# A change to a kernel

A Trainium2 kernel in raw Bass. Each change is traced through the code before it is run; then its result is given, and at the end why.

## The inputs

From the reference program:

~~~python
D_MODEL = 1024
BATCH = 1
SEQ = 512
DEPTH = 2
CHUNK = 64
HEAD_DIM = 64
GROUP_WIDTH = D_MODEL // 4
N_HEADS = GROUP_WIDTH // HEAD_DIM
ROPE_THETA = 10000.0
NEG_INF = -1e30
A_PREV_CHUNKS = 8
REL_CLIP = 128
MLA_NOPE_DIM = HEAD_DIM
MLA_ROPE_DIM = HEAD_DIM // 2
MLA_V_DIM = HEAD_DIM
MLA_Q_RANK = 192
MLA_KV_RANK = 128
Q_BLOCK = 128
SWA_WINDOW = 128
SWA_PREV_CHUNKS = SWA_WINDOW // CHUNK
SWA_KV_HEADS = 2
MEM_LEN = 256
MEM_HEADS = 4
SPLIT_WIDTHS = (
    GROUP_WIDTH, GROUP_WIDTH, GROUP_WIDTH, GROUP_WIDTH,
    MLA_Q_RANK, MLA_KV_RANK, MLA_ROPE_DIM, GROUP_WIDTH,
    GROUP_WIDTH, SWA_KV_HEADS * HEAD_DIM, SWA_KV_HEADS * HEAD_DIM, GROUP_WIDTH,
    GROUP_WIDTH, GROUP_WIDTH,
)
PROJ_WIDTH = sum(SPLIT_WIDTHS)
MIX_WIDTH = D_MODEL
FOURIER_WIDTH = MIX_WIDTH // 2
N_HEADS_2 = (MIX_WIDTH - FOURIER_WIDTH) // HEAD_DIM
N_KV_HEADS = 2
KV_GROUP = N_HEADS_2 // N_KV_HEADS
WINDOW = 128
BLOCK = 128
D_FF = 2816
CONV_WIDTH = 3
EPS = 1e-6
def setup_inputs(seed=0):
    out = dict(first_inputs(seed))
    for name, value in second_inputs(seed + 1).items():
        if name != "x":
            out[name + "_2"] = value
    return out
def setup_inputs(seed=0):
    import zlib
    import numpy as np
    out = dict(_drawn_inputs(seed))
    spreads = {}
    factors = {'rel_bias': 5.623,
     'mla_q_norm': 8.0,
     'w_uq': 2.736,
     'mla_kv_norm': 8.0,
     'swa_sinks': 8.0,
     'norm1_2': 3.302,
     'b_fourier_2': 3.193,
     'q_norm_2': 7.105,
     'k_norm_2': 7.786,
     'sink_2': 8.0,
     'g_fourier_out_2': 6.106,
     'g_attn_out_2': 5.27,
     'norm2_2': 5.481,
     'conv_b_2': 5.363}
    for name, (base, spread) in spreads.items():
        noise = np.random.default_rng([zlib.crc32(name.encode()), seed]).standard_normal(out[name].shape)
        drawn = base * np.exp(spread * noise) if base else spread * noise
        out[name] = __import__('jax').numpy.asarray(drawn.astype(out[name].dtype))
    for name, factor in factors.items():
        out[name] = (out[name] * factor).astype(out[name].dtype)
    return out
~~~

## The kernel

This version passes the check below. Parts that the changes do not touch are left out, as marked.

~~~python
from contextlib import ExitStack
import numpy as np
import concourse.bass as bass
from concourse import mybir
ALU = mybir.AluOpType
ACT = mybir.ActivationFunctionType
AX = mybir.AxisListType
F32 = mybir.dt.float32
F32R = mybir.dt.float32r
I32 = mybir.dt.int32
P = 128
DEPTH = 2
TOK = 512
DM = 1024
KD = DM // P
TT = TOK // P
HD = 64
# ... lines 18 to 30 left out
RING = 4
# ... lines 32 to 37 left out
def b1_chunk(l, k):
    return 2 * k if l == 0 and k < 2 else l * B1_CHUNKS + 2 + k
def b2_chunk(l, k):
    return B2_FIRST + l * B2_CHUNKS + k
def segments():
# ... lines 43 to 46 left out
    for l in range(DEPTH):
        if l:
# ... lines 49 to 52 left out
            segs.append((b2_chunk(l, 8), 4, SLOT, "mixed", row + 8, True, PIECES))
        c = b2_chunk(l, 12)
# ... lines 55 to 62 left out
W_IN_TILES = ["aq0", "aq1", "ak0", "ak1", "av0", "av1", "ag0", "ag1", "mq0", "mq1", "mg0", "mg1",
              "bkv", "bq0", "bq1", "ck", "cq0", "cq1", "cv", None, None, None, "cg0", "cg1", "bg0", "bg1"]
# ... lines 65 to 67 left out
def fourier_units(l):
    units = []
    for n in range(2, 2 * TT):
        units += [[], [("u", l, n % TT, n // TT)]]
    units += [[], [("A", l, 1, 0)]] + [[("A", l, cs, i)] for cs, i in ((0, 0), (1, 1), (0, 1))]
    units += [[("pq", l, n)] for n in range(5)]
    for o in range(4):
        units += [[("yP", l, o)], [("yQ", l, o)]]
    return units
def b1_units(l):
    units = []
    for t in ("bkv", "bq0", "bq1", "ck"):
        units += [[], [], [], [("w", l, t)]]
    units += [[("lat_ms", l)]] + [[], [], [], [("w", l, "cq0")]]
    units += [[("lat_q", l), ("lat_kv", l)]] + [[], [], [], [("w", l, "cq1")]] + [[], [], [], [("w", l, "cv")]]
# ... lines 83 to 88 stand in the diff
        units += [[]] * 7 + [[("w", l, t)]]
    return units
def units_in_step(block, t):
    return 3 if block == 1 and t < 4 else 2
def ring_plan():
    plan, uses, at, places = {}, [0] * 8, [0], [0]
    def take(*names, banks=range(RING)):
        for name in names:
            b = banks[at[0] % len(banks)]
            take_on(b, name)
            at[0] += 1
# ... lines 100 to 105 left out
    def interleave(pairs, units, block):
        n, left = 0, list(units)
        for t in range(len(pairs) + 2):
            if t < len(pairs):
                for it in pairs[t]:
                    plan[("S", it["n"])] = (None, pair_bank(it), uses[pair_bank(it)])
            if t >= 2 and (t - 2) % TT == TT - 1:
                take_on(n % 2, ("bc", pairs[t - 2][0]["o"]))
                n += 1
            if 1 <= t <= len(pairs):
                for it in pairs[t - 1]:
# ... lines 117 to 122 left out
    for l in range(DEPTH):
        for s in range(2):
            take(*[("w", l, t) for t in W_IN_TILES[2 * s:2 * s + 2]])
            if l == 0:
                take(*[(("mk", "mv")[s], l, t) for t in range(2)])
        take(*[("w", l, t) for t in W_IN_TILES[4:AHEAD]], ("tv", l, "av0"), ("tv", l, "av1"))
        interleave(pairs_block1(l), b1_units(l), 1)
        take(*[("wout", l, t) for t in range(KD)])
        ahead = l + 1 < DEPTH
        take(*[("mk", l + 1, 0)] * ahead, ("mean", l), ("mean_bc", l), *[("mk", l + 1, 1), ("mv", l + 1, 0)] * ahead, ("var", l), ("ln_bc", l),
             *[("mv", l + 1, 1)] * ahead)
    for l in range(DEPTH):
        take(("q", l, 0), ("q", l, 1))
        take_on(4, ("ms", 2 * l))
# ... lines 137 to 143 stand in the diff
        take(*[("wo", l, t) for t in range(KD)])
        for h, (f0, nf) in enumerate(HALVES):
            for f in range(f0, f0 + nf):
                take(("gate", l, f))
                if f == 1:
                    take_on(5, ("inv_bc", 2 * l + 1))
                take(("val", l, f))
                if f == 0:
                    take_on(4, ("ms", 2 * l + 1))
            take(*[("down", l, h, t) for t in range(KD)])
# ... lines 154 to 190 left out
def build(nc, dram, out):
# ... lines 192 to 194 left out
    with ctx:
# ... lines 196 to 210 left out
        probs = place("probs", [P, 3, TOK], F32)
        probs_t = place("probs_t", [P, 2, TOK], F32)
        tmp = place("tmp", [P, 4, TOK], F32)
        pos_i = place("pos_i", [P, TOK], I32, at[0] - 4 * TOK * 4)
        ident = place("ident", [P, P], F32)
# ... lines 216 to 230 left out
        rtok = place("rtok", [P, 8], F32)
# ... lines 232 to 241 left out
        qb, kb, vb = place1("qb", [P, 4, TOK]), place1("kb", [P, 4, TOK]), place1("vb", [P, TT, 256])
        qc, kc, vc = place1("qc", [P, 2, TOK]), place1("kc", [P, TOK]), place1("vc", [P, TT, P])
        qm = place1("qm", [P, 2, TOK])
        raw = place1("raw", [P, 3, TOK])
# ... lines 246 to 261 left out
        q2, k2, v2 = place1("q2", [P, 4, TOK]), place1("k2", [P, TOK]), place1("v2", [P, TT, P])
# ... lines 263 to 274 left out
        banks = [ctx.enter_context(nc.psum_tensor(f"ring{i}", [P, 512], F32)) for i in range(RING)]
        s_bank = [ctx.enter_context(nc.psum_tensor(f"scores{i}", [P, 512], F32)) for i in range(2)]
        o_bank = [ctx.enter_context(nc.psum_tensor(f"outs{i}", [P, 512], F32)) for i in range(2)]
        banks += s_bank + o_bank
        sems = {}
        def S(name):
            if name not in sems:
                sems[name] = ctx.enter_context(nc.semaphore(name))
            return sems[name]
        class Chain:
            def __init__(self, eng, name):
                self.eng, self.sem, self.n, self.i, self.per = eng, S(name), 0, None, 0
            def step(self, ins):
                self.n += 1
                ins.then_inc(self.sem, 1)
                self.eng.wait_ge(self.sem, self.n if self.i is None else self.i * self.per + self.n)
# ... lines 291 to 298 left out
        def wait_full(eng, name, i=None, per=0):
            v = ring[name][0] + 1
            eng.wait_ge(S("ring_full"), v if i is None else i * per + v)
        def freed(name):
            return S(f"ring_freed{ring[name][1]}")
        def wait_taken(eng, name, i=None, per=0):
            v = ring[name][2] + 1
            eng.wait_ge(freed(name), v if i is None else i * per + v)
# ... lines 307 to 310 left out
        def q_of(it):
            b, t, lo = it["branch"], it["pair"], 64 * it["par"]
            cols = slice(it["qt"] * P, it["qt"] * P + P)
            if b == "B":
                return qb[0:96, it["h"], cols]
            return {"A": qa, "C": qc, "M": qm, "W": q2}[b][lo:lo + 64, t, cols]
        def k_of(it, l):
# ... lines 318 to 324 left out
            return {"C": kc, "W": k2}[b][lo:lo + 64, cols]
        def v_of(it, l, j):
            b, h, kt = it["branch"], it["h"], it["k0"] + j
            if b == "M":
                return vm[:, kt, h * 64:h * 64 + 64]
            if b in "AB":
# ... lines 331 to 337 stand in the diff
                    for k in range(2):
# ... lines 339 to 345 stand in the diff
                            c = c0 + k + s
                            body(c % 2, lambda a, c=c: i * 2 + (c + a), i * 2 + (row + k + s),
                                 lambda a, c=c: i + (c // 2 + a), width, kind, True, by_act, pieces)
                for r in range(k + 2 * pairs, n):
                    c = c0 + r
# ... lines 351 to 356 stand in the diff
                sp.dma_start(w_stage[:, slot, 0:width], dram[kind][row]).then_inc(S(f"w_landed{slot}"), 16)
                if not reuse and slot == 0:
# ... lines 359 to 364 stand in the diff
                for dst, key in ((ident, "ident"), (ones, "ones")):
                    sp.dma_start(dst[:, :], dram[key]).then_inc(S("const_loaded"), 16)
# ... lines 367 to 373 stand in the diff
            def split(slot, chunk, row, use, width, kind, reuse, by_act, pieces):
                if not by_act:
                    pool.wait_ge(S(f"w_landed{slot}"), use(0) * 16 + 16)
                    if reuse:
                        pool.wait_ge(S("w_used"), chunk(-1))
                    for n in range(pieces):
                        cols = slice(n * width // pieces, (n + 1) * width // pieces)
                        ins = nc.gpsimd.tensor_tensor(w_hi[:, slot, cols], w_stage[:, slot, cols],
                                                      one_row[:, 0:1].to_broadcast([P, width // pieces]), ALU.mult)
                    ins.then_inc(S("w_hi_done"), 1)
                if not reuse and slot == 0:
                    return
                source = w_stage[:, slot, :]
                if by_act == "fold":
                    source, width = w_fold, 2 * FOLD_COLS
                    pool.wait_ge(S(f"w_landed{slot}"), use(0) * 16 + 16)
                    for n in range(pieces):
# ... lines 391 to 393 left out
                        ins = nc.gpsimd.tensor_tensor(w_fold[:, mirrored if 2 * n >= pieces else cols], w_stage[:, slot, cols],
                                                      w_stage[:, slot, mirrored], ALU.subtract if 2 * n >= pieces else ALU.add)
                    ins.then_inc(S("w_folded"), 1)
                pool.wait_ge(S("w_hi_done"), chunk(1))
                if not reuse:
                    pool.wait_ge(S("w_split"), 1)
                for n in range(pieces):
                    cols = slice(n * width // pieces, (n + 1) * width // pieces)
                    ins = nc.gpsimd.tensor_tensor(w_lo[:, slot, cols], source[:, cols], w_hi[:, slot, cols].bitcast(F32), ALU.subtract)
                ins.then_inc(S("w_split"), 1)
            stream_loop(pool, split)
        @block.tensor
        def _(pe):
# ... lines 407 to 410 left out
            def mm(o, lhs, rhs, start, stop, last=False):
                ins = nc.tensor.matmul(o, lhs, rhs, start=start, stop=stop, skip_group_check=True)
                if last:
                    ins.then_inc(S("ring_full"), 1)
                elif used[0]:
                    ins.then_inc(S("w_used"), 1)
                    used[0] = False
                return ins
            def r3(o, lh, ll, rh, rl, start, stop, last=False):
                mm(o, ll, rh, start, False)
                mm(o, lh, rl, False, False)
                mm(o, lh, rh, False, stop, last)
            def acquire(name, i=None, per=0):
                v = ring[name][2]
                if v > 0:
                    pe.wait_ge(freed(name), v if i is None else i * per + v)
# ... lines 427 to 439 stand in the diff
                       k == 0, k == KD - 1, k == KD - 1)
            def attention(pairs, l, block, between):
                N = len(pairs)
                for t in range(N + 2):
                    if t < N:
                        it = pairs[t][0]
                        if t == 0 or it["branch"] != pairs[t - 1][0]["branch"]:
                            operands_ready(it, l)
                        for it in pairs[t]:
                            nc.tensor.matmul(acquire(("S", it["n"]))[:, 0:it["nb"] * P], q_of(it), k_of(it, l),
                                             start=True, stop=True, skip_group_check=True).then_inc(S("scores_ready"), 1)
                    if t >= 2:
                        pair = pairs[t - 2]
# ... lines 453 to 459 left out
                        for j in range(it["nb"]):
                            for it in pair:
                                lo = 64 * it["par"]
                                ins = nc.tensor.matmul(o_bank[it["o"] % 2][lo:lo + 64, it["qt"] * P:it["qt"] * P + P], v_of(it, l, j),
                                                       probs_t[:, it["par"], j * P:j * P + P], start=(j == 0), stop=(j == it["nb"] - 1),
                                                       skip_group_check=True)
                                if j == it["nb"] - 1:
                                    ins.then_inc(S("pv_done"), 1)
                    if 1 <= t <= N:
                        for it in pairs[t - 1]:
                            pe.wait_ge(S("exp_done"), it["n"] + 1)
                            o = acquire(("T", it["n"]))
                            for j in range(it["nb"]):
                                ins = nc.tensor.transpose(o[:, j * P:j * P + P], probs[:, it["n"] % 3, j * P:j * P + P], ident[:, :])
                            ins.then_inc(S("ring_full"), 1)
# ... lines 475 to 478 left out
            def spread_heads(o):
                pe.wait_ge(S("inv_ready"), o + 1)
                b = acquire(("bc", o))
                for qt in range(TT):
                    for par in range(2):
                        c = 4 * par + qt
                        ins = nc.tensor.matmul(b[64 * par:64 * par + 64, qt * P:qt * P + P], row_inv[:, o % 2, c:c + 1].to_broadcast([P, HD]),
                                               ident[:, :], start=True, stop=True, skip_group_check=True)
                ins.then_inc(S("ring_full"), 1)
            def operands_ready(it, l):
                if it["branch"] == "W":
                    wait_taken(pe, ("k_bc", l))
                    wait_taken(pe, ("tv2", l))
# ... lines 492 to 497 left out
                if it["branch"] == "C":
                    wait_taken(pe, ("tv", l, "cv"))
                    pe.wait_ge(S("rope_done"), 11 * l + 7)
                if it["branch"] == "B":
                    for name in [("uk", l, h) for h in range(4)] + [("uv", l, t) for t in range(TT)] + [("uq", l, h) for h in range(4)]:
                        wait_taken(pe, name)
                    pe.wait_ge(S("rope_done"), 11 * l + 11)
            def mean(name, col, tiles, ready, first=True, last=True):
                o = acquire(name) if first else bank(name)
                for k, x in enumerate(tiles):
                    ready(k)
                    rows = x.shape[0]
                    for t in range(TT):
                        ins = nc.tensor.matmul(o[:, col + t:col + t + 1], x[:, t * P:t * P + P], ones[0:rows, 0:1],
                                               start=(first and k == 0 and t == 0), stop=(k == len(tiles) - 1), skip_group_check=True)
                if last:
                    ins.then_inc(S("ring_full"), 1)
            def spread(name, r, col):
                o = acquire(name)
                for t in range(TT):
                    ins = nc.tensor.transpose(o[:, t * P:t * P + P], r[:, col + t:col + t + 1].to_broadcast([P, P]), ident[:, :])
                ins.then_inc(S("ring_full"), 1)
            def after(name, first):
                return lambda k: pe.wait_ge(S(name), first + k + 1)
            def transpose_all(name, source, x):
                wait_taken(pe, source)
                o = acquire(name)
                for j in range(TT):
                    ins = nc.tensor.transpose(o[:, j * P:j * P + P], x[:, j * P:j * P + P], ident[:, :])
                ins.then_inc(S("ring_full"), 1)
            def later_projections(l, c0):
# ... lines 529 to 549 left out
                yield from tile("cq0", 4, c, lambda k: slice(k * 256, k * 256 + P))
                pe.wait_ge(S("lat_inv"), l + 1)
                spread(("lat_q", l), rtok, 0)
                spread(("lat_kv", l), rtok, 4)
                yield
                yield from tile("cq1", 4, c, lambda k: slice(k * 256 + P, k * 256 + 2 * P))
# ... lines 556 to 561 left out
                for h in range(4):
                    o = acquire(("uk", l, h))
# ... lines 564 to 567 left out
                transpose_all(("tv", l, "cv"), ("w", l, "cv"), qb[:, 2, :])
                yield
                for t in range(TT):
                    o = acquire(("uv", l, t))
# ... lines 572 to 574 left out
                    if t % 2 == 1:
                        yield
                for h in range(4):
                    o = acquire(("uq", l, h))
                    w = slice(h * 96, h * 96 + 96)
                    w1 = slice(384 + h * 96, 384 + h * 96 + 96)
                    r3(o[0:96, :], w_hi[:, c % 2, w], w_lo[:, c % 2, w], lat_h[:, 0, :], lat_l[:, 0, :], True, False)
# ... lines 582 to 587 stand in the diff
                o = acquire(("u", l, t, ch))
                for k in range(KD):
                    if halves and k == KD // 2:
                        yield
                    r3(o[:, 0:256], xh[:, k, t * P:t * P + P], xl[:, k, t * P:t * P + P],
                       w_hi[:, c % 2, k * 256:k * 256 + 256], w_lo[:, c % 2, k * 256:k * 256 + 256],
                       k == 0, k == KD - 1, k == KD - 1)
            def fourier(l, c0):
                for n in range(2, 2 * TT):
                    if n == TT:
                        begin_chunk(c0 + 4)
                    yield from u_tile(l, c0 + 3 + n // TT, n % TT, n // TT, halves=True)
# ... lines 600 to 604 left out
                def sequence_transform(cs, i, last=True):
                    pe.wait_ge(S("u_split"), 2 * TT * l + TT * (i + 1))
                    o = acquire(("A", l, cs, i))
# ... lines 608 to 673 left out
            for l in range(DEPTH):
# ... lines 675 to 684 left out
                with pe.Fori(0, AHEAD // 4 - 1) as i:
                    for s in range(2, 4):
                        begin_chunk(i * 2 + (c0 + s))
                        for t in range(2):
                            proj(("w", l, W_IN_TILES[2 * s + t]), (c0 + s) % 2, t, i, 1)
                pe.wait_ge(S("const_loaded"), 16 * 4)
                for t in range(2):
                    transpose_all(("tv", l, f"av{t}"), ("w", l, f"av{t}"), qb[:, t, :])
                attention(PAIRS[l], l, 1, later_projections(l, c0))
                c = c0 + 13
                with pe.Fori(0, 2) as i:
                    for s in range(2):
                        begin_chunk(i * 2 + (c + s))
                        for t in range(2):
                            o = acquire(("wout", l, 2 * s + t), i, 1)
# ... lines 700 to 709 left out
                spread(("mean_bc", l), stat, 0)
                if ahead:
                    memory(l + 1, 0, 1)
                    memory(l + 1, 1, 0)
                mean(("var", l), 0, [g[:, k, :] for k in range(0, KD, 2)], after("centred_sum", KD // 2 * l))
                pe.wait_ge(S("ln_inv"), l + 1)
                spread(("ln_bc", l), rtok, 0)
                if ahead:
# ... lines 718 to 742 stand in the diff
                for t in (0, 1, 2, 3, 4):
# ... lines 744 to 749 stand in the diff
                    o = acquire(("hmt", l))
                    for j in range(TT):
                        ins = nc.tensor.transpose(o[:, j * P:j * P + P], probs[:, 0, j * P:j * P + P], ident[:, :])
                    ins.then_inc(S("ring_full"), 1)
                begin_chunk(c0 + 3)
                for _ in u_tile(l, c0 + 3, 0, 0):
                    pass
# ... lines 757 to 760 left out
                o = acquire(("k_bc", l))
                for j in range(TT):
                    for h in range(2):
                        ins = nc.tensor.matmul(o[h * HD:h * HD + HD, j * P:j * P + P], head_inv[:, 4, j, h:h + 1].to_broadcast([P, HD]),
                                               ident[:, :], start=True, stop=True, skip_group_check=True)
                ins.then_inc(S("ring_full"), 1)
# ... lines 767 to 770 left out
                spread(("yf_bc", l), rtok, 0)
                spread(("ya_bc", l), rtok, 4)
# ... lines 773 to 785 left out
                for h, (f0, nf) in enumerate(HALVES):
                    first = 0
                    if h == 0:
# ... lines 789 to 794 left out
                        proj(("gate", l, 1), (c + 1) % 2, 0)
                        pe.wait_ge(S("norm_inv"), 2 * l + 2)
                        spread(("inv_bc", 2 * l + 1), rtok, 0)
                        proj(("val", l, 1), (c + 1) % 2, 1)
                    with pe.Fori(0, (nf - first) // 2) as i:
                        for s in range(2):
                            f = f0 + first + s
                            begin_chunk(i * 2 + (c + first + s))
                            proj(("gate", l, f), (c + first + s) % 2, 0, i, 1)
                            proj(("val", l, f), (c + first + s) % 2, 1, i, 1)
                    c += nf
                    pe.wait_ge(S("act_split"), FT * l + f0 + nf - 2)
                    with pe.Fori(0, 2) as i:
                        for s in range(4):
                            begin_chunk(i * 4 + (c + s))
                            o = acquire(("down", l, h, s), i, 1)
# ... lines 811 to 815 left out
                                   k == 0, k == nf - 1, k == nf - 1)
                    c += KD
        @block.scalar
        def _(act):
            A = nc.scalar.activation
            chain = Chain(act, "act_chain")
            def load(dst, src, name):
# ... lines 823 to 832 stand in the diff
                first, last = (0, width) if half is None else (half * width // 2, (half + 1) * width // 2)
                source = w_stage[:, c % 2, :] if folded is None else w_fold
                if half != 1:
                    if folded is None:
                        act.wait_ge(S(f"w_landed{c % 2}"), c // 2 * 16 + 16)
                    else:
# ... lines 839 to 841 left out
                ins = A(w_hi[:, c % 2, first:last], source[:, first:last], ACT.Copy)
                if half != 0:
                    ins.then_inc(S("w_hi_done"), 1)
# ... lines 845 to 858 left out
            def take_memory(l, half, t):
                name = (("mk", "mv")[half], l, t)
                wait_full(act, name)
                A((km, vm)[half][:, t, :], bank(name)[:, 0:MEM], ACT.Copy).then_inc(freed(name), 1)
# ... lines 863 to 896 left out
            def evac(name, dst, func=ACT.Copy, rows=slice(0, P), cols=slice(0, TOK), **kw):
                wait_full(act, name)
                A(dst, bank(name)[rows, cols], func, **kw).then_inc(freed(name), 1)
            for l in range(DEPTH):
                def w(t):
                    return ("w", l, t)
# ... lines 903 to 929 left out
                for t in range(2):
                    evac(w(f"mg{t}"), g[:, 6 + t, :], ACT.Silu)
                def token_major(name, dst):
                    wait_full(act, name)
                    A(dst, bank(name)[:, :].rearrange("p (j c) -> p j c", j=TT), ACT.Copy).then_inc(freed(name), 1)
                for t in range(2):
                    token_major(("tv", l, f"av{t}"), va[:, :, t * P:t * P + P])
                def later_projections():
                    slot = [0]
                    def until(n):
                        while slot[0] < n:
                            slot[0] += 1
                            yield
                    def round_halves(n, c):
                        for half in range(2):
                            yield from until(n + half)
                            round_chunk(c, half=half)
                    for n, k, name, rows, sq_rows in ((3, 2, "bkv", P, P), (7, 0, "bq0", P, P), (11, 1, "bq1", 96, 64)):
                        if name != "bq0":
                            yield from round_halves(n - 3, b1_chunk(l, 7 if name == "bkv" else 8))
                        yield from until(n)
                        wait_full(act, w(name))
                        chain.step(A(raw[0:rows, k, :], bank(w(name))[0:rows, :], ACT.Copy))
                        A(tmp[0:sq_rows, k, :], bank(w(name))[0:sq_rows, :], ACT.Square).then_inc(freed(w(name)), 1)
                    yield from until(15)
                    evac(w("ck"), kc[:, :])
                    yield from until(16)
                    round_chunk(b1_chunk(l, 9), half=0)
                    wait_full(act, ("lat_ms", l))
                    chain.step(A(stat[:, 0:4], bank(("lat_ms", l))[:, 0:4], ACT.Sqrt, bias=V("eps6"), scale=1024.0 / 192))
# ... lines 960 to 973 stand in the diff
                        act.wait_ge(S("lat_normed"), 3 * l + k + 1)
                        A(lat_h[0:rows, j, :], raw[0:rows, j, :], ACT.Copy).then_inc(S("lat_hi"), 1)
                    yield from until(25)
# ... lines 977 to 984 stand in the diff
                    evac(w("cv"), qb[:, 2, :])
                    for n in range(2):
                        yield from until(30 + n)
                        round_chunk(b1_chunk(l, 11), half=n)
                        for h in (2 * n, 2 * n + 1):
                            evac(("uk", l, h), kb[0:64, h, :], rows=slice(0, 64))
                    yield from until(32)
                    token_major(("tv", l, "cv"), vc[:, :, :])
                    for n in range(2):
                        yield from until(33 + n)
                        for t in (2 * n, 2 * n + 1):
                            evac(("uv", l, t), vb[:, t, :], cols=slice(0, 256))
                    for n in range(2):
# ... lines 998 to 1021 stand in the diff
                if ahead:
                    load(mem_f[:, :, :], dram["mem"], "mem_loaded")
                    load_bias(l + 1)
                round_chunk(b1_chunk(l, 14))
                round_chunk(b1_chunk(l, 15))
                if ahead:
                    split_memory(l + 1)
                round_chunk(b1_chunk(l, 16))
                if ahead:
                    for half in range(2):
                        round_chunk(mem_chunk(l + 1, half))
                    take_memory(l + 1, 0, 0)
                else:
                    act.wait_ge(S("rope_done"), 11 * DEPTH)
                    load(cos64[:, :], dram["cos_w"], "tables_loaded")
                    load(sin64[:, :], dram["sin_w"], "tables_loaded")
                    load(head_ones[:, :], dram["head_ones"], "tables_loaded")
# ... lines 1039 to 1041 left out
                if ahead:
                    take_memory(l + 1, 0, 1)
                    round_chunk(b1_chunk(l + 1, 0))
                    take_memory(l + 1, 1, 0)
                evac(("var", l), stat[:, 4:8], ACT.Sqrt, cols=slice(0, 4), bias=V("eps5"))
# ... lines 1047 to 1053 left out
                if ahead:
                    take_memory(l + 1, 1, 1)
                    round_chunk(b1_chunk(l + 1, 1))
# ... lines 1057 to 1059 left out
            for l in range(DEPTH):
                def norm_std(name, n=4, scale=1.0):
                    wait_full(act, name)
                    A(stat[:, 0:n], bank(name)[:, 0:n], ACT.Sqrt, bias=V("eps6"), scale=scale).then_inc(freed(name), 1)
                norm_std(("ms", 2 * l))
                for t in range(5):
                    name = ("q", l, t) if t < 4 else ("k", l)
                    wait_full(act, name)
# ... lines 1068 to 1082 stand in the diff
                def u_side(n):
                    name = ("u", l, n % TT, n // TT)
                    wait_full(act, name)
                    A(eo[:, n % 2, 0, :], bank(name)[:, P:2 * P], ACT.Copy, scale=rtok[:, n % TT:n % TT + 1]).then_inc(S("u_side"), 1)
                def parts(tile, n):
                    return tile[:, n % TT, :].rearrange("p (s c) -> p s c", s=2)[:, :, n // TT * P:n // TT * P + P]
                def u_hi(n):
# ... lines 1090 to 1093 left out
                round_chunk(b2_chunk(l, 4))
                def fourier():
                    for n in range(2, 2 * TT):
                        if n == 2:
                            u_hi(0)
                        if n in (4, 5):
                            round_chunk(b2_chunk(l, 5), half=n - 4)
# ... lines 1101 to 1106 left out
                    round_chunk(b2_chunk(l, 6))
# ... lines 1108 to 1113 left out
                    for n in range(5):
                        name, rows = ("pq", l, n), slice(0, P if n < 4 else 1)
                        wait_full(act, name)
                        A(pq_h[rows, n, :], bank(name)[rows, 0:SEQF], ACT.Copy).then_inc(S("pq_hi"), 1)
# ... lines 1118 to 1209 left out
        def _(dve):
# ... lines 1211 to 1261 left out
            def rope(swapped, x, rows, cosine, sine, outs, sem):
                v.tensor_tensor(swapped, swapped, sine[rows, :], ALU.mult).then_inc(S("sine_part"), 1)
# ... lines 1264 to 1266 left out
                for dst in outs:
                    v.tensor_tensor(dst, x, swapped, ALU.add).then_inc(S(sem), 1)
# ... lines 1269 to 1335 left out
            def x_lo(k, gain=None):
                dve.wait_ge(S("x_hi"), KD * x_stage[0] + k + 1)
                if gain is None:
                    ins = v.tensor_tensor(xl[:, k, :], xt[:, k, :], xh[:, k, :].bitcast(F32), ALU.subtract)
                else:
                    ins = v.scalar_tensor_tensor(out=xl[:, k, :], in0=xt[:, k, :], scalar=V(gain, k), in1=xh[:, k, :].bitcast(F32),
                                                 op0=ALU.mult, op1=ALU.subtract)
                ins.then_inc(S("x_split"), 1)
                if k == KD - 1:
                    x_stage[0] += 1
            for l in range(DEPTH):
# ... lines 1347 to 1351 left out
                def later_projections():
                    slot = [0]
                    def until(n):
                        while slot[0] < n:
                            slot[0] += 1
                            yield
                    yield from until(16)
                    wait_taken(dve, ("lat_ms", l))
                    v.reciprocal(rtok[:, :], stat[:, :]).then_inc(S("lat_inv"), 1)
# ... lines 1361 to 1365 left out
                    v.scalar_tensor_tensor(out=raw[0:64, 1, :], in0=raw[0:64, 1, :], scalar=V(("gq", l), 1, 1, slice(0, 64)),
# ... lines 1367 to 1371 left out
                    v.scalar_tensor_tensor(out=raw[:, 2, :], in0=raw[:, 2, :], scalar=V(("gkv", l)), in1=bank(name)[:, :],
# ... lines 1373 to 1375 left out
                    yield from until(22)
                    dve.wait_ge(S("ck_swapped"), 64 * (l + 1))
                    rope(tmp[:, 3, :], kc[:, :], full, cos64, sin64, [kc[:, :]], "rope_done")
                    dve.wait_ge(S("kr_swapped"), 32 * (l + 1))
                    rope(tmp[rr, 2, :], raw[rr, 1, :], rr, cos32, sin32, [kb[rr, h, :] for h in range(4)], "rope_done")
                    yield from until(25)
                    dve.wait_ge(S("pv_done"), 64 * l + 16)
                    for k, (j, rows) in enumerate(((0, P), (1, 64), (2, P))):
                        dve.wait_ge(S("lat_hi"), 3 * l + k + 1)
                        v.tensor_tensor(lat_l[0:rows, j, :], raw[0:rows, j, :], lat_h[0:rows, j, :].bitcast(F32), ALU.subtract).then_inc(S("lat_split"), 1)
                    yield from until(27)
                    dve.wait_ge(S("cq0_swapped"), 64 * (l + 1))
                    rope(tmp[:, 0, :], qc[:, 0, :], full, cos64, sin64, [qc[:, 0, :]], "rope_done")
                    yield from until(32)
                    dve.wait_ge(S("cq1_swapped"), 64 * (l + 1))
                    rope(tmp[:, 1, :], qc[:, 1, :], full, cos64, sin64, [qc[:, 1, :]], "rope_done")
                    for h in range(4):
                        yield from until(41 + h // 2)
                        if h == 0:
# ... lines 1395 to 1401 stand in the diff
                    if n in (0, 2):
                        for t in range(2):
                            wait_taken(dve, ("w", l, f"{'am'[n // 2]}g{t}"))
                    if n == 4:
                        dve.wait_ge(S("gates_ready"), l + 1)
                        wait_taken(dve, ("w", l, "cg1"))
# ... lines 1408 to 1449 left out
                v.reciprocal(rtok[:, 0:4], stat[:, 4:8]).then_inc(S("ln_inv"), 1)
# ... lines 1451 to 1463 left out
            for l in range(DEPTH):
                def norm_inv(n):
                    wait_taken(dve, ("ms", n))
                    v.reciprocal(rtok[:, 0:4], stat[:, 0:4]).then_inc(S("norm_inv"), 1)
                    name = ("inv_bc", n)
                    wait_full(dve, name)
                    v.tensor_copy(tmp[:, 0, :], bank(name)[:, :]).then_inc(freed(name), 1)
# ... lines 1471 to 1486 left out
                def scaled(t):
                    name = ("q", l, t) if t < 4 else ("k", l)
                    dve.wait_ge(S("head_sq"), 5 * l + t + 1)
                    v.scalar_tensor_tensor(out=q2[:, t, :] if t < 4 else k2[:, :], in0=bank(name)[:, :], scalar=V(("qn" if t < 4 else "kn", l)),
                                           in1=tmp[:, 0, :], op0=ALU.mult, op1=ALU.mult).then_inc(freed(name), 1)
                def rotated(t):
                    dve.wait_ge(S(f"q_swapped{t // 2}" if t < 4 else "k_swapped"), 64 * (l + 1))
# ... lines 1494 to 1505 left out
                v.tensor_tensor(tmp[:, 3, :], bank(name)[:, :], tmp[:, 0, :], ALU.mult).then_inc(freed(name), 1)
# ... lines 1507 to 1523 left out
                v.tensor_tensor(k2[:, :], k2[:, :], bank(name)[:, :], ALU.mult).then_inc(freed(name), 1)
                def u_fold(n):
                    name, t = ("u", l, n % TT, n // TT), n % TT
                    dve.wait_ge(S("u_side"), 2 * TT * l + n + 1)
                    for part, op in ((1, ALU.add), (2, ALU.subtract)):
                        ins = v.scalar_tensor_tensor(out=eo[:, n % 2, part, :], in0=bank(name)[:, 0:P], scalar=rtok[:, t:t + 1],
                                                     in1=eo[:, n % 2, 0, :], op0=ALU.mult, op1=op)
                    ins.then_inc(freed(name), 1)
# ... lines 1532 to 1538 left out
                def fourier():
# ... lines 1540 to 1556 left out
                    for n in range(5):
                        name, rows = ("pq", l, n), slice(0, P if n < 4 else 1)
# ... lines 1559 to 1584 left out
                v.reciprocal(rtok[:, :], stat[:, :]).then_inc(S("mix_inv"), 1)
# ... lines 1586 to 1606 left out
                for h, (f0, nf) in enumerate(HALVES):
                    def glu(i, first):
                        for s in range(2):
                            f = FT * l + f0 + first + s
                            for kind, c in (("gate", 0), ("val", 1)):
                                name = (kind, l, f0 + first + s)
                                wait_full(dve, name, i, 4)
                                v.tensor_tensor(bank(name)[:, :], bank(name)[:, :], tmp[:, 0, :], ALU.mult).then_inc(S("normed"), 1)
# ... lines 1615 to 1651 left out
def head_cols(heads, first=0):
# ... lines 1653 to 1655 left out
def layouts(i):
# ... lines 1657 to 1659 left out
    mixed = []
    mem_kv = lambda l, half: padded(tiles_of(x["w_mem_kv"][l][:, half * 256:half * 256 + 256]))
    c_order = [0, 2, 1, 3]
    for l in range(DEPTH):
        w = x["w_in"][l]
        cols = {}
        for name, first in (("aq", 0), ("ak", 256), ("av", 512), ("ag", 768), ("bg", 1376), ("mq", 2400), ("mg", 2656)):
            for t in range(2):
                cols[f"{name}{t}"] = w[:, first + t * P:first + t * P + P]
        for name, first in (("cq", 1632), ("cg", 2144)):
# ... lines 1670 to 1675 left out
        uq = x["w_uq"][l]
# ... lines 1677 to 1687 left out
        rows = np.concatenate([np.arange(512), head_cols(c_order, 512), np.arange(768, 1024)])
# ... lines 1689 to 1785 left out
~~~

## The check

Each version is built for the chip and then run in the instruction-level simulator with its race detector on. The run must end, and the outputs must be finite and agree with the reference within bounds. A version can fail by a data race, a semaphore race, a deadlock, NaN or inf, wrong values, a read of memory that it has not written, or a refusal by the build. The simulator fills memory that was never written with NaN and refuses most reads of bytes that still belong to an earlier tile.

## Change 1, to the kernel above

~~~diff
--- before.py
+++ after.py
@@ -83,6 +83,7 @@
     units += [[("uk", l, 0), ("uk", l, 1)], [("uk", l, 2), ("uk", l, 3)], [("tv", l, "cv")]]
     for name in ("uv", "uq"):
         units += [[(name, l, 0), (name, l, 1)], [(name, l, 2), (name, l, 3)]]
+    units += [[]]
     for t in ("cg0", "cg1"):
         units += [[], [], [], [("w", l, t)]]
     for t in ("bg0", "bg1"):
@@ -137,7 +138,7 @@
         take(("q", l, 2))
         take_on(5, ("inv_bc", 2 * l))
         take(("q", l, 3), ("k", l), ("v", l))
-        for b, name in ((2, ("tv2", l)), (3, ("hms", l)), (0, ("u", l, 0, 0)), (5, ("hmt", l)), (1, ("u", l, 1, 0)), (4, ("k_bc", l))):
+        for b, name in ((3, ("hms", l)), (2, ("tv2", l)), (0, ("u", l, 0, 0)), (5, ("hmt", l)), (1, ("u", l, 1, 0)), (4, ("k_bc", l))):
             take_on(b, name)
         interleave(pairs_block2(l), fourier_units(l), 2)
         take(("mix_ms", l), ("yf_bc", l), ("ya_bc", l))
@@ -331,7 +332,7 @@
                 return {"A": va, "B": vb}[b][:, kt, h * 64:h * 64 + 64]
             return {"C": vc, "W": v2}[b][:, kt, it["par"] * 64:it["par"] * 64 + 64]
         block = ctx.enter_context(nc.Block())
-        def stream_loop(eng, body):
+        def stream_loop(eng, body, written_out=False):
             for c0, n, width, kind, row, by_act, pieces in segments():
                 k = 0
                 if n == 2 or c0 == 0:
@@ -339,7 +340,7 @@
                         c = c0 + k
                         body(c % 2, lambda a, c=c: c + a, row + k, lambda a, c=c: c // 2 + a, width, kind, c >= 2, by_act, pieces)
                     k = 2
-                pairs = (n - k) // 2
+                pairs = 0 if written_out and kind == "mixed" else (n - k) // 2
                 if pairs:
                     with eng.Fori(0, pairs) as i:
                         for s in range(2):
@@ -351,6 +352,36 @@
                     body(c % 2, lambda a, c=c: c + a, row + r, lambda a, c=c: c // 2 + a, width, kind, True, by_act, pieces)
         @block.sync
         def _(sp):
+            def swap_halves(dst, src, rows, half, name):
+                for first in range(rows.start, rows.stop, 2 * half):
+                    for a, b in ((first, first + half), (first + half, first)):
+                        sp.dma_start(dst[a:a + half], src[b:b + half]).then_inc(S(name), 16)
+            def swaps_behind(c):
+                for l in range(DEPTH):
+                    if c == b1_chunk(l, 10):
+                        wait_taken(sp, ("w", l, "ck"))
+                        wait_full(sp, ("lat_ms", l))
+                        swap_halves(tmp[:, 3, :], kc[:, :], slice(0, P), 32, "ck_swapped")
+                        swap_halves(tmp[:, 2, :], raw[:, 1, :], slice(64, 96), 16, "kr_swapped")
+                    if c == b1_chunk(l, 11):
+                        for t in range(2):
+                            wait_taken(sp, ("w", l, f"cq{t}"))
+                            swap_halves(tmp[:, t, :], qc[:, t, :], slice(0, P), 32, f"cq{t}_swapped")
+                    if c == b1_chunk(l, 13):
+                        for h in range(4):
+                            wait_taken(sp, ("uq", l, h))
+                        sp.wait_ge(S("rope_done"), 11 * l + 7)
+                        swap_halves(tmp[:, :, :], qb[:, :, :], slice(64, 96), 16, "uq_swapped")
+                    if c == b2_chunk(l, 3):
+                        for t in range(2):
+                            wait_taken(sp, ("q", l, t))
+                        swap_halves(g[:, 0:2, :], q2[:, 0:2, :], slice(0, P), 32, "q_swapped0")
+                    if c == b2_chunk(l, 4):
+                        for t in (2, 3):
+                            wait_taken(sp, ("q", l, t))
+                        swap_halves(g[:, 2:4, :], q2[:, 2:4, :], slice(0, P), 32, "q_swapped1")
+                        wait_taken(sp, ("k", l))
+                        swap_halves(g[:, 4, :], k2[:, :], slice(0, P), 32, "k_swapped")
             def load(slot, chunk, row, use, width, kind, reuse, by_act, pieces):
                 if reuse:
                     sp.wait_ge(S("w_split"), chunk(-1))
@@ -359,6 +390,8 @@
                     sp.dma_start(mem_f[:, :, :], dram["mem"]).then_inc(S("mem_loaded"), 16)
                 elif not reuse:
                     load_constants()
+                if kind == "mixed":
+                    swaps_behind(chunk(0))
             def load_constants():
                 sp.dma_start(vec[:, :], dram["vec"]).then_inc(S("vec_loaded"), 16)
                 sp.dma_start(pos_i[:, :], bass.AP(dram["pos"].tensor, 0, [[0, P], [1, TOK]])).then_inc(S("pos_loaded"), 16)
@@ -367,7 +400,7 @@
                 sp.dma_start(masks[:, :, :], dram["masks"]).then_inc(S("const_loaded"), 16)
                 sp.dma_start(convw[:, :, :, :], dram["convw"]).then_inc(S("const_loaded"), 16)
                 sp.dma_start(bias_r[:, :, :], bass.AP(dram["relb"].tensor, 1, [[1, P], [BIAS_ROW, 4], [1, TOK]])).then_inc(S("bias_loaded"), 16)
-            stream_loop(sp, load)
+            stream_loop(sp, load, written_out=True)
         @block.gpsimd
         def _(pool):
             pool.wait_ge(S("one_row_set"), 1)
@@ -427,13 +460,15 @@
                 return bank(name)
             def wtile(arr, slot, k, t):
                 return arr[:, slot, k * 256 + t * P:k * 256 + t * P + P]
-            def proj(name, slot, t, i=None, per=0, ready=None, halves=False):
+            def proj(name, slot, t, i=None, per=0, ready=None, halves=False, midway=None):
                 o = acquire(name, i, per)
                 for k in range(KD):
                     if halves and k == 0:
                         pe.wait_ge(S("first_split"), 1)
                     if halves and k == KD // 2:
                         pe.wait_ge(S("w_split"), 1)
+                    if midway is not None and k == KD // 2:
+                        midway()
                     if ready is not None:
                         pe.wait_ge(S("x_split"), ready + k + 1)
                     r3(o[:, :], wtile(w_hi, slot, k, t), wtile(w_lo, slot, k, t), xh[:, k, :], xl[:, k, :],
@@ -582,6 +617,7 @@
                     r3(o[0:96, :], w_hi[0:64, c % 2, w1], w_lo[0:64, c % 2, w1], lat_h[0:64, 1, :], lat_l[0:64, 1, :], False, True, True)
                     if h % 2 == 1:
                         yield
+                yield
                 yield from pair_of_tiles(CHUNK_CG)
                 yield from pair_of_tiles(CHUNK_BG, 8)
             def u_tile(l, c, t, ch, halves=False):
@@ -718,25 +754,20 @@
                     memory(l + 1, 1, 1)
             for l in range(DEPTH):
                 c0 = b2_chunk(l, 0)
+                def spread_norm():
+                    pe.wait_ge(S("norm_inv"), 2 * l + 1)
+                    spread(("inv_bc", 2 * l), rtok, 0)
                 for t in range(4):
                     c = c0 + t // 2
                     if t % 2 == 0:
                         begin_chunk(c)
-                    proj(("q", l, t), c % 2, t % 2, ready=KD * (DEPTH + 2 * l) if t == 0 else None)
+                    proj(("q", l, t), c % 2, t % 2, ready=KD * (DEPTH + 2 * l) if t == 0 else None, midway=spread_norm if t == 2 else None)
                     if t == 1:
                         mean(("ms", 2 * l), 0, [g[:, 0, :]], after("sq_sum", (KD - 1) * (2 * l + 1) - 1))
-                    if t == 2:
-                        pe.wait_ge(S("norm_inv"), 2 * l + 1)
-                        spread(("inv_bc", 2 * l), rtok, 0)
                 c = c0 + 2
                 begin_chunk(c)
                 proj(("k", l), c % 2, 0)
                 proj(("v", l), c % 2, 1)
-                wait_taken(pe, ("v", l))
-                o = acquire(("tv2", l))
-                for j in range(TT):
-                    ins = nc.tensor.transpose(o[:, j * P:j * P + P], tmp[:, 3, j * P:j * P + P], ident[:, :])
-                ins.then_inc(S("ring_full"), 1)
                 o = acquire(("hms", l))
                 pe.wait_ge(S("head_sq"), 5 * (l + 1))
                 pe.wait_ge(S("tables_loaded"), 48)
@@ -744,6 +775,11 @@
                     g0 = 32 * (t % 4)
                     ins = nc.tensor.matmul(o[g0:g0 + 32, :], head_ones[:, 2:34] if t < 4 else head_ones[:, 0:32], head_sq(t),
                                            start=(t < 4), stop=(t > 0), skip_group_check=True)
+                ins.then_inc(S("ring_full"), 1)
+                wait_taken(pe, ("v", l))
+                o = acquire(("tv2", l))
+                for j in range(TT):
+                    ins = nc.tensor.transpose(o[:, j * P:j * P + P], tmp[:, 3, j * P:j * P + P], ident[:, :])
                 ins.then_inc(S("ring_full"), 1)
                 def head_columns():
                     wait_taken(pe, ("hms", l))
@@ -823,10 +859,6 @@
                 act.dma_start(dst, src).then_inc(S(name), 16)
             for k in range(0, KD, 2):
                 load(xt[:, k:k + 2, :], dram["x"][:, k:k + 2, :], f"x_loaded{k // 2}")
-            def swap_halves(dst, src, rows, half, name):
-                for first in range(rows.start, rows.stop, 2 * half):
-                    for a, b in ((first, first + half), (first + half, first)):
-                        act.dma_start(dst[a:a + half], src[b:b + half]).then_inc(S(name), 16)
             def load_bias(l):
                 load(bias_r[:, :, :], bass.AP(dram["relb"].tensor, l * 4 * BIAS_ROW + 1, [[1, P], [BIAS_ROW, 4], [1, TOK]]), "bias_loaded")
             def round_chunk(c, width=SLOT, half=None, folded=None):
@@ -960,14 +992,8 @@
                     evac(("lat_ms", l), stat[:, 4:8], ACT.Sqrt, cols=slice(4, 8), bias=V("eps6"), scale=1024.0 / 128)
                     yield from until(17)
                     round_chunk(b1_chunk(l, 9), half=1)
-                    wait_taken(act, w("ck"))
-                    swap_halves(tmp[:, 3, :], kc[:, :], slice(0, P), 32, "ck_swapped")
-                    swap_halves(tmp[:, 2, :], raw[:, 1, :], slice(64, 96), 16, "kr_swapped")
                     yield from until(20)
                     evac(w("cq0"), qc[:, 0, :], scale=0.125)
-                    yield from until(21)
-                    wait_taken(act, w("cq0"))
-                    swap_halves(tmp[:, 0, :], qc[:, 0, :], slice(0, P), 32, "cq0_swapped")
                     yield from until(24)
                     act.wait_ge(S("pv_done"), 64 * l + 16)
                     for k, (j, rows) in enumerate(((0, P), (1, 64), (2, P))):
@@ -977,8 +1003,6 @@
                     evac(w("cq1"), qc[:, 1, :], scale=0.125)
                     yield from until(26)
                     round_chunk(b1_chunk(l, 10), half=0)
-                    wait_taken(act, w("cq1"))
-                    swap_halves(tmp[:, 1, :], qc[:, 1, :], slice(0, P), 32, "cq1_swapped")
                     yield from until(27)
                     round_chunk(b1_chunk(l, 10), half=1)
                     yield from until(29)
@@ -998,24 +1022,19 @@
                         yield from until(35 + n)
                         for h in (2 * n, 2 * n + 1):
                             evac(("uq", l, h), qb[0:96, h, :], rows=slice(0, 96), scale=SCALE_B)
-                    yield from until(37)
-                    for h in range(4):
-                        wait_taken(act, ("uq", l, h))
-                    act.wait_ge(S("rope_done"), 11 * l + 7)
-                    swap_halves(tmp[:, :, :], qb[:, :, :], slice(64, 96), 16, "uq_swapped")
                     yield from round_halves(38, b1_chunk(l, 12))
-                    yield from until(40)
+                    yield from until(41)
                     evac(w("cg0"), g[:, 4, :])
-                    yield from until(44)
+                    yield from until(45)
                     evac(w("cg1"), g[:, 5, :], ACT.Silu)
                     wait_taken(act, w("cg0"))
                     A(g[:, 4, :], g[:, 4, :], ACT.Silu).then_inc(S("gates_ready"), 1)
                     yield from round_halves(46, b1_chunk(l, 13))
                     for t in range(2):
-                        yield from until(52 + 8 * t)
+                        yield from until(53 + 8 * t)
                         evac(w(f"bg{t}"), g[:, 2 + t, :], ACT.Silu)
                     for n in range(7):
-                        yield from until(61 + n // 2)
+                        yield from until(62 + n // 2)
                         split_out(l, n)
                 attention(PAIRS[l], l, 1, lambda it: None, lambda it: split_out(l, 7) if it["o"] % 8 == 7 else None, later_projections())
                 ahead = l + 1 < DEPTH
@@ -1068,15 +1087,10 @@
                     A(head_sq(t), bank(name)[:, :], ACT.Square).then_inc(S("head_sq"), 1)
                     if t in (1, 3):
                         round_chunk(b2_chunk(l, 2 + t // 2))
-                        for n in (t - 1, t):
-                            wait_taken(act, ("q", l, n))
-                        swap_halves(g[:, t - 1:t + 1, :], q2[:, t - 1:t + 1, :], slice(0, P), 32, f"q_swapped{t // 2}")
-                wait_taken(act, ("k", l))
-                swap_halves(g[:, 4, :], k2[:, :], slice(0, P), 32, "k_swapped")
+                evac(("hms", l), probs[:, 0, :])
                 name = ("tv2", l)
                 wait_full(act, name)
                 A(v2[:, :, :], bank(name)[:, :].rearrange("p (j c) -> p j c", j=TT), ACT.Copy).then_inc(freed(name), 1)
-                evac(("hms", l), probs[:, 0, :])
                 act.wait_ge(S("head_ms"), l + 1)
                 chain.step(A(head_inv[:, 0:4, :, :], head_inv[:, 0:4, :, :], ACT.Sqrt, bias=V("eps6x64"), scale=64.0))
                 A(head_inv[:, 4, :, :], head_inv[:, 4, :, :], ACT.Sqrt, bias=V("eps6")).then_inc(S("head_std"), 1)
@@ -1395,7 +1409,7 @@
                             dve.wait_ge(S("uq_swapped"), 32 * (l + 1))
                         rope(tmp[rr, h, :], qb[rr, h, :], rr, cos32, sin32, [qb[rr, h, :]], "rope_done")
                     for n in range(7):
-                        yield from until(61 + n // 2)
+                        yield from until(62 + n // 2)
                         out_lo(l, n)
                 def scale_gate(it):
                     n, tile, name = it["o"] % 8, it["tile"], ("bc", it["o"])
~~~

### Trace

**Step 1: the hunks in order.**
- `b1_units` gains one empty unit after `uq`.
- `ring_plan` puts `hms` (bank 3) ahead of `tv2` (bank 2). Its neighbours `take(("q", l, 2))` and `take_on(5, ("inv_bc", 2 * l))` are unchanged.
- `stream_loop` gains `written_out`, which unrolls "mixed" segments for SP.
- SP gains `swap_halves` and `swaps_behind`, touching tmp, g, kc, qc, qb, q2, k2, raw and the `*_swapped` semaphores.
- `proj` gains `midway`, called at k == 4.
- The PE generator gains one `yield` after `uq`.
- In block 2, `spread(("inv_bc", 2 * l))` moves from after `proj(("q", l, 2))` into its middle, and `hms` goes ahead of `tv2`.
- ACT loses all its swaps and the waits with them; its slots 40, 44, 52 + 8t and 61 become 41, 45, 53 + 8t and 62. `hms` is evacuated before `tv2`.
- DVE's `out_lo` slot goes from 61 to 62.

**Step 2: do the block 1 unit counts agree?** Four tiles take units 0 to 15, `lat_ms` takes 16, cq0 17-20, lat_q/lat_kv 21, cq1 22-25 and cv 26-29. Then uk takes 30 and 31, tv 32, uv 33 and 34, uq 35 and 36. The new empty unit is 37, cg0 is 38-41, cg1 42-45, bg0 46-53, bg1 54-61. ACT's `until(41)`, `until(45)`, `until(53 + 8 * t)` match, and `62` follows bg1. The PE's bare `yield` stands for unit 37. Rounding of chunk 12 at slot 38 now meets cg0's start at unit 38. Chunk 8 at slot 8 with bq1 starting at unit 8 has the same relation, and the PE's first matmul of a tile needs nothing from ACT's later code in that slot. The counts agree.

**Step 3: are the swap increments right?** Rows 0 to 128 with half 32 give two values of `first`, so 4 DMAs and 64. Rows 64 to 96 with half 16 give 2 DMAs and 32. DVE waits for `64 * (l + 1)` and `32 * (l + 1)`, and each name has one call per layer. The Trainium skill's DMA page says only the full count means that the data landed; these waits ask for full multiples.

**Step 4: can SP block its own supplier in block 1?** At chunk 10 SP has issued load 10 and waits for ck (slot 15) and `lat_ms` (slot 16). These use chunk 7 and earlier data. At chunk 11 it waits for cq1, taken at slot 25, from chunk 8. At chunk 13 it waits for all uq (slots 35, 36) and `rope_done` 11l + 7. The seven are ck 1, kr 4, cq0 1, cq1 1, all fed by earlier swaps. Chunk 12, rounded at slot 38, was loaded before chunk 13. No cycle appears. Whether these segments carry kind "mixed" is in left-out lines.

**Step 5: do the swaps overwrite live bytes?** `tmp[:, 2, :]` holds bkv's squares, read by the `lat_ms` mean; `wait_full(sp, ("lat_ms", l))` closes that. That wait also precedes the cq swaps into tmp 0 and 1. The uq swap over tmp rows 64 to 96 stands behind `rope_done` 11l + 7, after the last earlier rope read. raw rows 64 to 96 were written by ACT before it freed bq1, which the mean needed.

**Step 6: the block 2 swaps.** At `b2_chunk(l, 3)` SP waits for q0 and q1 taken. DVE's `scaled` frees them after `norm_inv`, so after the mean that reads `g[:, 0, :]`. Chunk 2 was issued before, so ACT's `round_chunk(b2_chunk(l, 2))` is fed. At chunk 4 it waits for q2, q3 and k, whose weights are in chunks 1 and 2. No cycle here either.

**Step 7: `hms` before `tv2`.** The plan, the PE and ACT all change to the same order. `hms` waits for `head_sq` 5(l + 1), which ACT increments before its evacuations. Closed.

**Step 8: does the midway spread keep the order of `ring_full`?** The consumer waits with `v = ring[name][0] + 1` on the one counter `ring_full`, so position in the plan must be the order of the PE's increments. The second norm shows the convention: the plan has gate 1, then `inv_bc`, then val 1, and the PE issues exactly that. For the first norm the plan still reads q2, then `inv_bc`, then q3. Let q2's threshold be V; `inv_bc`'s is then V + 1, and q3's is V + 2. The body of `take_on` is left out, but the version before, which issued q2 and then `inv_bc`, passes with this plan order.

Now the PE is run for t = 2. `acquire(("q", l, 2))` is followed by k = 0 to 3, each an `r3` with `last` False. At k == 4 `midway()` runs `pe.wait_ge(S("norm_inv"), 2 * l + 1)` and `spread`, whose last transpose does `then_inc(S("ring_full"), 1)`. The counter becomes V. Then k = 4 to 7 write q2's bank, and k == 7 raises the counter to V + 1.

**Step 9: who is misled?** ACT at t = 2 does `wait_full(act, name)` for q2, which is V, met by the `inv_bc` transpose. It then runs `A(head_sq(t), bank(name)[:, :], ACT.Square)` on q2's bank, while twelve matmuls into that bank have no order with it. DVE waits for `inv_bc` at V + 1, which merely makes it late by q2's second half; it is safe and does not deadlock.

**Step 10: does another wait hold ACT back?** Between t = 1 and t = 2 ACT runs `round_chunk(b2_chunk(l, 2))`, which can need only the landed chunk and the use of chunk 0, met by q2's first matmul. The former `wait_taken(act, ("q", l, n))` for n = 0, 1 would have passed through DVE's wait for `inv_bc` at V + 1, and so after q2. Those waits are removed. Nothing printed orders q2's final matmul before ACT's Square. The Trainium skill's PSUM page adds that a TensorE write and a ScalarE read in one bank and quadrant at once raise a collision, and are not arbitrated.

**Step 11: other kinds of failure.** Both increments come from the PE in program order, so the count is deterministic and no semaphore race arises between engines. If ACT happened to be late, the numbers would be right, yet the accesses would still be unordered. If it is early, `head_sq` for q2 is made from half sums. That comes after the race.

**Step 12: weighing.** The slot shift, the SP swaps and the `hms` exchange hold on the printed lines. The unpaired move of `inv_bc` into q2 leaves ACT's q2 read released four k steps early, on every schedule, first in layer 0 of block 2. The forecast is a data race on q2's PSUM bank between the PE's matmuls and ACT's Square.

Verdict before the run: it fails with a data race (chance of passing: 4 in 100).

### Result

The version failed with a data race.

~~~text
PsumBankConflict: PSUM bank conflict (core 0): Activation READ(ring2) and the earlier PE WRITE(ring2) both use PSUM bank 2, partitions 0-31, and nothing orders them: the earlier instruction is PE instruction #2792 and engine Activation is only synchronized with PE instructions through #2780.
Prior Instruction I-4371 :  PE Matmult out=[dt.float32@ring2_set:[[512, 128], [1, 512]]] in=[dt.float32r@xh_53_set+3584:[[4096, 128], [1, 512]], dt.float32r@w_hi_49_set+3856:[[4128, 128], [1, 128]]] start_tensor_calc=False stop_tensor_calc=True tile_size=(128, 128) tile_position=(0, 0)  update:S[ring_full]++1
Current Instruction I-8823 : ACT Activation wait:S[ring_full]>=262 out=[dt.float32@probs_56_set+1024:[[1536, 128], [1, 512]]] in=[dt.float32@ring2_set:[[512, 128], [1, 512]], 0, 1, 0] func=ActivationFunctionType.Square  update:S[head_sq]++1
~~~

## Trying a fix

Steps 8 to 10 found it. ACT's `head_sq` Square waits for `ring_full` >= 262, V in step 8, now supplied by the `inv_bc` spread. PE #2780 to #2792 spans q2's last twelve matmuls on `ring2`. The plan must number `inv_bc` first, as the PE signals.

~~~diff
--- before.py
+++ after.py
@@ -136,6 +136,6 @@
         take(("q", l, 0), ("q", l, 1))
         take_on(4, ("ms", 2 * l))
+        take_on(5, ("inv_bc", 2 * l))
         take(("q", l, 2))
-        take_on(5, ("inv_bc", 2 * l))
         take(("q", l, 3), ("k", l), ("v", l))
         for b, name in ((3, ("hms", l)), (2, ("tv2", l)), (0, ("u", l, 0, 0)), (5, ("hmt", l)), (1, ("u", l, 1, 0)), (4, ("k_bc", l))):
~~~

`inv_bc` now gets V and q2 gets V + 1, as the PE increments them, so ACT's Square waits for q2's last matmul. The banks and their use counts stay, because `inv_bc` sits on bank 5 and q2 in the rotation. The midway wait needs only the mean and ACT's earlier `norm_std`, so no cycle shows. The remaining risk is a second fault in the moved swaps or in left-out lines. Chance of passing: 88 in 100.

The patched version passed the check.

The run confirms that the patched version passes; it was not run on a chip. The patch cures the fault and gives up nothing of the change. The twelve matmuls are #2781 to #2792, since #2780 is already synchronized. The forecast's "needs only the mean and ACT's earlier `norm_std`" omits DVE's `v.reciprocal`, which increments `norm_inv`. Its unchanged use counts rest on `take_on`, left out. The second norm's plan needs no mending.

## Why change 1 failed

`wait_full` turns an item's place in `ring_plan` into a threshold on one shared counter, so plan order must equal the order in which the PE increments it. That rule comes from the code. Before the change the same plan lines were right, because the PE spread `inv_bc` after q2's last matmul. A chip can be harmed too: ACT may square a partial sum, and by the Trainium skill's PSUM page a colliding read raises an error and mostly returns wrong data.

The trace in hindsight. The forecast was right. Steps 8 to 10 decided it, and they hold. Step 8 inferred the numbering, because the body of `take_on` is left out; the wait value and the one reordering after which the check passes support it. Step 4 left open whether the segments are "mixed", and step 10 relied on left-out parts of `round_chunk`. The patched version keeps the SP swaps, the slot shifts and the `hms` exchange, so the check found no fault in them together; no run tested one of them alone. Step 10's claim that the removed waits for q0 and q1 would have delayed ACT past q2 follows from the printed `scaled` and `norm_inv`, but was not run. No second fault showed.

To carry over. When a PE operation that increments a shared completion counter is moved into or across another, check that the plan giving consumers their thresholds moves with it, and recount the first consumer's wait against the actual increment order.
